# A change to a kernel

A Trainium2 kernel in raw Bass. Each change is traced through the code before it is run; then its result is given, and at the end why.

## The inputs

From the reference program:

~~~python
D_MODEL = 1024
BATCH = 1
SEQ = 512
DEPTH = 1
HEAD_DIM = 64
N_ATTN_HEADS = 8
N_KV_GROUPS = 2
HEADS_PER_GROUP = N_ATTN_HEADS // N_KV_GROUPS
ATTN_WIDTH = N_ATTN_HEADS * HEAD_DIM
CONV_WIDTH = D_MODEL - ATTN_WIDTH
KV_WIDTH = N_KV_GROUPS * HEAD_DIM
N_BRANCH = 3
CMP_BLOCK = 32
CMP_STRIDE = 16
CMP_HIDDEN = 4 * HEAD_DIM
SEL_BLOCK = 64
SEL_TOPK = 16
WINDOW = 512
Q_BLOCK = 128
CONV_K = 3
D_FF = 4 * D_MODEL
IN_WIDTH = ATTN_WIDTH + 6 * KV_WIDTH + N_BRANCH * N_ATTN_HEADS + 3 * CONV_WIDTH
EPS = 1e-6
NEG = -1e30
FORCE_BONUS = 1e4
CHUNK = 64
N_MOD = 6
M_HEADS = 4
M_QK_DIM = 128
M_V_DIM = 256
M_QK_WIDTH = M_HEADS * M_QK_DIM
M_V_WIDTH = M_HEADS * M_V_DIM
CONV_WIDTH_2 = 4
A_HEADS = 8
Q_LORA = 384
KV_LORA = 256
QK_NOPE = 128
QK_ROPE = 64
V_HEAD = 128
A_V_WIDTH = A_HEADS * V_HEAD
ROPE_THETA = 10000.0
N_BRANCHES = 2
IN_SIZES = (M_QK_WIDTH, M_QK_WIDTH, M_V_WIDTH, M_V_WIDTH, M_HEADS, M_HEADS,
            Q_LORA, KV_LORA, QK_ROPE, N_BRANCHES * D_MODEL)
def setup_inputs(seed=0):
    out = dict(first_inputs(seed))
    for name, value in second_inputs(seed + 1).items():
        if name != "x":
            out[name + "_2"] = value
    return out
def setup_inputs(seed=0):
    import zlib
    import numpy as np
    out = dict(_drawn_inputs(seed))
    spreads = {}
    factors = {'g_q': 7.37,
     'g_k': 8.0,
     'b_cmp1': 8.0,
     'b_cmp2': 7.417,
     'g_out': 3.832,
     'g_ffn_norm': 3.667,
     'mod_b_2': 4.92,
     'norm1_g_2': 8.0,
     'conv_w_2': 2.841,
     'conv_b_2': 200.0,
     'igate_b_2': 200.0,
     'fgate_b_2': 7.639,
     'q_norm_g_2': 8.0,
     'kv_norm_g_2': 8.0,
     'w_uq_2': 4.741,
     'norm2_g_2': 7.352,
     'b_group_2': 7.872,
     'b_router_2': 26.764,
     'final_norm_g_2': 21.048}
    for name, (base, spread) in spreads.items():
        noise = np.random.default_rng([zlib.crc32(name.encode()), seed]).standard_normal(out[name].shape)
        drawn = base * np.exp(spread * noise) if base else spread * noise
        out[name] = __import__('jax').numpy.asarray(drawn.astype(out[name].dtype))
    for name, factor in factors.items():
        out[name] = (out[name] * factor).astype(out[name].dtype)
    return out
~~~

## The kernel

This version passes the check below. Parts that the changes do not touch are left out, as marked.

~~~python
from contextlib import ExitStack
import concourse.bass as bass
import numpy as np
from concourse import mybir
F32 = mybir.dt.float32
F32R = mybir.dt.float32r
I32 = mybir.dt.int32
ALU = mybir.AluOpType
ACT = mybir.ActivationFunctionType
AX = mybir.AxisListType
P = 128
T = 512
D = 1024
NT = T // P
KT = D // P
PC = 256
PIECE = KT * PC
# ... lines 18 to 35 left out
NE = 32
NEG_ = 4
EG = NE // NEG_
BS = 64
OVER = 16
NBLK = NE + OVER
AHEAD = 4
WE = 3 * PIECE
NSLOT = 6
WS = 4
# ... lines 46 to 63 left out
    at, out = 0, {}
# ... lines 65 to 69 left out
PAR = columns([("g_mix", 8), ("g_ffn", 8), ("g_out", 8), ("g_q", 1), ("g_k", 3), ("b_cmp1", 4), ("pe", 32),
               ("conv_w", 12), ("w_cmp2", 256), ("b_cmp2", 128), ("c", 8), ("mod_b", 48)])
PAR2 = columns([("g_1", 8), ("g_2", 8), ("conv_w2", 32), ("conv_b2", 8), ("g_cq", 3), ("g_ckv", 2), ("b_if", 8), ("b_gr", 36)])
TAB3 = columns([("dec", 32), ("iota", NBLK), ("thr", 8), ("tok", 2 * NT), ("iota_r", BS), ("iota_b", NBLK + 2), ("final_g", D)])
TAB3_N = TAB3["final_g"][0]
SMW = columns([("gl", KT * 24)])
SMW2 = columns([("if", KT * 8), ("gr", KT * 36)])
TAB2 = columns([("cos", NT * 32), ("sin", NT * 32), ("causal", T), ("chunk", T)])
CON = columns([("ident", P), ("tri", P), ("one", 1), ("mhalf", 1)])
# ... lines 79 to 81 left out
def plan_groups():
# ... lines 83 to 110 left out
                g += [("mod", m, "v")]
                m += 1
# ... lines 113 to 119 stand in the diff
    g += [("crow", h, "v") for h in range(MH)]
    g += [("vm", t, "a") for t in range(8)]
# ... lines 122 to 134 left out
    g += [("yaT", i, "v") for i in range(8)]
    for j in range(4):
# ... lines 137 to 146 stand in the diff
GRING = 3
def last_groups():
# ... lines 149 to 178 left out
def build(nc, x, wp, par_d, con_d, smw_d, bias_d, par2_d, smw2_d, tab2_d, tab3_d, wexp, out):
    with ExitStack() as ctx:
        def sb(name, n, dt=F32):
            return ctx.enter_context(nc.sbuf_tensor(name, [P, n], dt))
        sems = {}
        def S(name):
            if name not in sems:
                sems[name] = ctx.enter_context(nc.semaphore(name))
            return sems[name]
        X = sb("X", NT * D)
        raw = sb("raw", 2 * PIECE)
        par = sb("par", PAR["_"][1])
        con = sb("con", CON["_"][1])
        smh, sml = sb("smh", SMW2["_"][1], F32R), sb("sml", SMW2["_"][1], F32R)
        st = sb("st", 384)
# ... lines 194 to 199 stand in the diff
                return dense.enter_context(nc.sbuf_tensor(name, [P, n], dt))
            wh, wl = part("wh", 2 * PIECE), part("wl", 2 * PIECE)
# ... lines 202 to 204 left out
        dn_h, gu_h, dn_l = sb("dn_h", PIECE), sb("gu_h", 2 * PIECE), sb("dn_l", PIECE)
        gu_y, dn_y = sb("gu_y", 2 * PIECE), [sb(f"dn_y{i}", PIECE) for i in range(2)]
        smw = arena[:, 0:SMW["_"][1]]
        smw2 = arena[:, 0:SMW2["_"][1]]
        x_spill = nc.dram_tensor("x_spill", (P, NT * D), F32).ap()
        Xv = X[:, :].rearrange("p (t n) -> p t n", t=NT)
        def AR(a, n):
            return arena[:, a:a + n]
        def cols(t, table, name):
            a, b = table[name]
            return t[:, a:b]
        ident = cols(con, CON, "ident")
        one = cols(con, CON, "one")
# ... lines 218 to 222 left out
        Oat = Zq
# ... lines 224 to 230 stand in the diff
        pTc = csv.rearrange("p (r n) -> p r n", r=2)
# ... lines 232 to 259 left out
        Hhv, Hlv = (t[:, :].rearrange("p (k n) -> p k n", k=KT) for t in (Hh, Hl))
# ... lines 261 to 266 left out
        def small(n):
            nst[0] += n
            assert nst[0] <= 384
            return st[:, nst[0] - n:nst[0]]
# ... lines 271 to 288 left out
        modv = modc.rearrange("p (m k) -> p m k", m=6)
        nst[0] = 64
        ss2, ms2, rstd2 = small(NT), small(NT), small(NT)
        aff1, aff2 = small(KT), small(KT)
# ... lines 293 to 297 left out
        cc_ = small(16).rearrange("p (t n) -> p t n", t=NT)
        nm, emn, den, rr = small(16), small(16), small(16), small(16)
# ... lines 300 to 305 stand in the diff
        To = AR(4096, 4096).rearrange("p (t n) -> p t n", t=NT)
# ... lines 307 to 334 left out
        g1row = AR(4096, 1024)
# ... lines 336 to 342 stand in the diff
        g2row = AR(13312, 512)
        yb = AR(13824, D).rearrange("p (u n) -> p u n", u=2)
        tab3 = AR(14848, TAB3_N)
        at = [14848 + TAB3_N]
        final_g = gu_w[0][:, 0:D]
        def AT(n):
            at[0] += n
            assert at[0] <= 18560
            return AR(at[0] - n, n)
        def v3(n):
            return AT(NT * n).rearrange("p (t n) -> p t n", t=NT)
        Lg, gsh, gex, okey = v3(36), v3(4), v3(4), v3(4)
        oh_g, insh, key8, oh1, oh2, d2 = v3(4), v3(8), v3(8), v3(8), v3(8), v3(8)
# ... lines 356 to 362 stand in the diff
        ps64 = AT(32)
        own64 = AT(32)
        cmpe = AT(OVER)
        bexpf = AT(OVER)
        dst_r, dst_b = AT(8), AT(8)
        dst_ri = AT(8).bitcast(I32)
        place = AR(12288, 8 * BS).rearrange("p (c n) -> p c n", c=8)
        block_tok = AR(12288 + 8 * BS, 8 * (NBLK + 2)).rearrange("p (c n) -> p c n", c=8)
# ... lines 371 to 377 stand in the diff
        idxc, idxp = AT(WS).bitcast(I32), AT(WS).bitcast(I32)
        nblkf = AT(1)
        nblk_i = AT(1).bitcast(I32)
        actf = AT(2 * P).rearrange("p (u n) -> p u n", u=2)
        tanhg, acth = (raw[BS:P, n:n + 512].rearrange("p (u n) -> p u n", u=2) for n in (0, 512))
        xg = raw[:, :].rearrange("p (u n) -> p u n", u=WS)
# ... lines 384 to 386 left out
        SA = [ctx.enter_context(nc.psum_tensor(f"SA{i}", [P, 512], F32)) for i in range(2)]
        PB = [ctx.enter_context(nc.psum_tensor(f"PB{i}", [P, 512], F32)) for i in range(2)]
        OB = ctx.enter_context(nc.psum_tensor("OB", [P, 512], F32))
        SPL = {p: n for n, p in enumerate(split_pieces())}
        ORDER = all_pieces()
        def wait_group(eng, what, i):
            eng.wait_ge(S("group_filled"), GIDX[what, i] + 1)
            return G[GIDX[what, i] % GRING]
        def free_group(ins, what, i):
            ins.then_inc(S("bank_freed_" + GROUPS[GIDX[what, i]][2]), 1)
        def wait_freed(eng, what, i):
            e, n = freed_count(GIDX[what, i])
            eng.wait_ge(S("bank_freed_" + e), n)
# ... lines 400 to 436 left out
        def _(sp):
            def expert_gu(b):
                sp.dma_start(wgu[b % NSLOT], wexp[b, :, 0:2 * PIECE]).then_inc(S(f"gu_loaded{b % NSLOT}"), 16)
            def expert_dn(b):
                sp.dma_start(wdn[b % NSLOT], wexp[b, :, 2 * PIECE:WE]).then_inc(S(f"down_loaded{b % NSLOT}"), 16)
# ... lines 442 to 446 left out
            for n, p in enumerate(ORDER):
# ... lines 448 to 459 left out
                slot, loaded, _ = raw_slot(p)
                sp.dma_start(slot, wp[n]).then_inc(loaded, 16)
# ... lines 462 to 469 stand in the diff
                if p == ("vm", 0):
# ... lines 471 to 481 left out
                if p == ("wout", 0):
                    sp.wait_ge(S("values_summed"), A0 + len(aunits))
                    sp.dma_start(X[:, :], x_spill).then_inc(S("x_back"), 16)
                if n == 1:
                    sp.wait_ge(S("sml_done"), 1)
                    sp.dma_start(AR(0, BIAS["_"][1]), bias_d).then_inc(S("bias_loaded"), 16)
            wait_freed(sp, "ba", 7)
            sp.dma_start(tab3, tab3_d[:, 0:TAB3_N]).then_inc(S("tab3_loaded"), 16)
            expert_gu(1)
            expert_dn(1)
            expert_dn(2)
# ... lines 493 to 509 stand in the diff
                sp.wait_ge(S("y_ready"), b + 1)
                expert_dn(b + NSLOT)
            sp.wait_ge(S("bexp_ready"), 1)
            blocks = sp.value_load(nblk_i[0:1, :], min_val=0, max_val=OVER)
            with sp.Fori(0, OVER // WS) as i:
                for v in range(WS):
                    with sp.If(WS * i + v < blocks):
                        e = sp.value_load(bexp_i[0:1, bass.ds(WS * i + v, 1)], min_val=0, max_val=NE - 1)
                        s, _ = over_slot(v)
                        sp.wait_ge(S("up_ready"), NE - WS + WS * i + v + 1)
                        sp.dma_start(wgu[s].rearrange("p (o n) -> p o n", o=1),
                                     wexp[bass.ds(e, 1), :, 0:2 * PIECE].rearrange("o p n -> p o n")).then_inc(S(f"gu_loaded{s}"), 16)
                        sp.wait_ge(S("y_ready"), NE - WS + WS * i + v + 1)
# ... lines 523 to 534 left out
        def _(pool):
            c = [0]
            def own(ins):
                c[0] += 1
                ins.then_inc(S("pool_step"), 1)
                pool.wait_ge(S("pool_step"), c[0])
# ... lines 541 to 548 left out
            sp_list = split_pieces()
# ... lines 550 to 554 left out
            pool.tensor_tensor(sml[:, 0:SMW["_"][1]], smw, smh[:, 0:SMW["_"][1]].bitcast(F32), ALU.subtract).then_inc(S("sml_done"), 1)
# ... lines 556 to 579 left out
            pool.wait_ge(S("ss_x"), 2)
            pool.wait_ge(S("ss_last"), 2)
            rstd_of(rstd, ms, ss, NT, D).then_inc(S("rstd_x"), 1)
# ... lines 583 to 585 left out
            pool.wait_ge(S("ss_x"), 3)
# ... lines 587 to 593 stand in the diff
            low(sp_list[NC3])
# ... lines 595 to 598 left out
            for p in sp_list[NC3 + 1:]:
                low(p)
# ... lines 601 to 609 stand in the diff
                pool.indirect_dma_start(xg[0:BS, v, :], None, xn_rows, bass.IndirectOffsetOnAxis(ap=index, axis=0),
                                        bounds_check=T - 1, oob_is_err=False).then_inc(S(f"xg_loaded{v}"), 16)
            def scatter(u, index):
                pool.indirect_dma_start(y_rows, bass.IndirectOffsetOnAxis(ap=index, axis=0), yb[:, u, :], None,
                                        bounds_check=4 * T - 1, oob_is_err=False).then_inc(S(f"y_stored{u}"), 16)
# ... lines 615 to 623 left out
            pool.wait_ge(S("bexp_ready"), 1)
# ... lines 625 to 648 left out
        def _(act):
            c = [0]
            def own(ins):
                c[0] += 1
                ins.then_inc(S("act_step"), 1)
                act.wait_ge(S("act_step"), c[0])
            sp_list = split_pieces()
            def high(s):
                if s >= len(sp_list):
                    return
                if s >= 2:
                    wait_used(act, sp_list[s - 2])
                act.activation(wh[:, split_slot(s)], wait_raw(act, sp_list[s]), ACT.Copy).then_inc(S("high_split"), 1)
            def squares(n, junk, sums, updates):
                for t in range(NT - 1):
                    if n == 0:
                        act.wait_ge(S(f"x_loaded{t}"), 16)
                    elif t % 2 == 0:
                        wait_freed(act, *updates[t // 2])
                    ins = act.activation(junk[:, t, :], Xv[:, t, :], ACT.Square, accum_out=sums[:, t:t + 1])
                ins.then_inc(S("ss_x"), 1)
            def norm_rows(n, dst, factor):
                act.wait_ge(S("rstd_x"), n + 1)
                for t in (1, 2):
                    act.activation(dst[:, t, :], Xv[:, t, :], ACT.Copy, scale=factor[:, t:t + 1]).then_inc(S("rows_normed"), 1)
# ... lines 674 to 736 left out
            def unit(u):
# ... lines 738 to 740 left out
                act.activation(SP[:, u % 2, 0:nk], SP[:, u % 2, 0:nk], ACT.Exp, scale=-1.0, bias=nmax[:, u % 2:u % 2 + 1],
                               accum_out=rsum[:, ((u // 8) % 2) * 8 + h:((u // 8) % 2) * 8 + h + 1]).then_inc(S("probs_ready"), 1)
# ... lines 743 to 781 left out
            for r in range(FQ):
                for j in range(4):
                    high(s)
                    s += 1
                    for f in range(2):
# ... lines 787 to 794 left out
                        act.activation(Yhv[:, 2 * j + f, :], frelu[:, i % 2, :], ACT.Square).then_inc(S("ffn_high"), 1)
# ... lines 796 to 798 left out
            NB1 = len(first_pieces()) + len(ffn_pieces())
# ... lines 800 to 807 stand in the diff
                act.activation(Hhv[:, f, :], b[:, :], ACT.Identity, scale=aff1[:, f:f + 1], bias=modv[:, 0, f:f + 1]).then_inc(S("h2_high"), 1)
            for i in range(8):
# ... lines 810 to 818 left out
                if i >= 1:
                    act.wait_ge(S("conv2_done"), i)
                    act.activation(cth[:, (i - 1) % 2, :], cacc[:, (i - 1) % 2, :], ACT.Tanh, scale=0.5).then_inc(S("conv2_tanh"), 1)
# ... lines 822 to 899 left out
            def aunit(u):
# ... lines 901 to 903 left out
                act.activation(SP3[:, u % 2, 0:nk], SP3[:, u % 2, 0:nk], ACT.Exp, scale=-1.0, bias=nmax2[:, u % 2:u % 2 + 1],
                               accum_out=rsum2[:, (q % 2) * 8 + h:(q % 2) * 8 + h + 1]).then_inc(S("probs_ready"), 1)
            for t in range(len(aunits) + 4):
                if t < len(aunits):
                    aunit(t)
                if t >= 11 and (t - 11) % 8 == 0:
                    q = (t - 11) // 8
                    for i in range(2):
                        b = wait_group(act, "yaT", 2 * q + i)
                        act.activation(Yhv[:, 4 * i:4 * i + 4, q * P:(q + 1) * P], b[:, :].rearrange("p (f n) -> p f n", f=4), ACT.Copy).then_inc(S("yaT_high"), 1)
# ... lines 914 to 924 left out
            for f in range(KT):
                act.wait_ge(S("merged_done"), f + 1)
                act.activation(Hhv[:, f, :], merged[:, f, :], ACT.Copy).then_inc(S("merged_high"), 1)
# ... lines 928 to 945 stand in the diff
            act.activation(e2, m2, ACT.Exp).then_inc(S("second_exp"), 1)
            def turned_copy(b):
# ... lines 948 to 950 left out
                act.activation(actf[:, b % 2, :], AB[b % 2][:, 0:2 * BS], ACT.Copy).then_inc(S("act_copied"), 1)
            for b in range(NE):
# ... lines 953 to 957 left out
                act.activation(tanhg[:, b % 2, :], GU[b % 2][0:BS, 0:256], ACT.Tanh, scale=0.5).then_inc(S("tanh_ready"), 1)
# ... lines 959 to 975 left out
        def _(dve):
            c = [0]
            def own(ins):
                c[0] += 1
                ins.then_inc(S("dve_step"), 1)
                dve.wait_ge(S("dve_step"), c[0])
            def square_last(dst, sums, *update):
                if update:
                    wait_freed(dve, *update)
                else:
                    for t in (0, NT - 1):
                        dve.wait_ge(S(f"x_loaded{t}"), 16)
                dve.tensor_tensor_reduce(dst[:, NT - 1, :], Xv[:, NT - 1, :], Xv[:, NT - 1, :], 1.0, 0.0, ALU.mult, ALU.add,
                                         sums[:, NT - 1:NT]).then_inc(S("ss_last"), 1)
            def norm_rows(n, dst, factor):
                dve.wait_ge(S("rstd_x"), n + 1)
                for t in (0, 3):
                    dve.tensor_scalar(dst[:, t, :], Xv[:, t, :], factor[:, t:t + 1], None, ALU.mult).then_inc(S("rows_normed"), 1)
# ... lines 994 to 1287 left out
                        m += 1
# ... lines 1289 to 1295 stand in the diff
            dve.wait_ge(S("aff_ready"), 1)
            norm_rows(2, hraw2, rstd2)
# ... lines 1298 to 1306 left out
            b = wait_group(dve, "ifT", 0)
            free_group(dve.tensor_tensor(ifr, b[:, 0:32].rearrange("p (t n) -> p t n", t=NT),
                                         cols(par, PAR2, "b_if").unsqueeze(1).to_broadcast([P, NT, 8]), ALU.add), "ifT", 0)
            wait_freed(dve, "ifT", 0)
# ... lines 1311 to 1316 stand in the diff
                dve.wait_ge(S("conv2_tanh"), i + 1)
# ... lines 1318 to 1421 left out
            for t in range(NT):
                b = wait_group(dve, "qr", t)
                bx = b[:, :].rearrange("p (h n) -> p h n", h=8)
                dst = qrr[:, t, :].rearrange("p (h n) -> p h n", h=8)
# ... lines 1426 to 1472 left out
            def merged_low(f):
                dve.wait_ge(S("merged_high"), f + 1)
                dve.tensor_tensor(Hlv[:, f, :], merged[:, f, :], Hhv[:, f, :].bitcast(F32), ALU.subtract).then_inc(S("merged_low"), 1)
            for i in range(8):
# ... lines 1477 to 1483 left out
                wait_freed(dve, "ba", i)
# ... lines 1485 to 1525 stand in the diff
            first_of(oh_g, okey, gsh, 4)
            own(dve.tensor_tensor(ing4.rearrange("p (t e g) -> p t e g", t=NT, e=EG), Lg[:, :, 4:36].rearrange("p t (g e) -> p t e g", g=NEG_),
# ... lines 1528 to 1533 left out
            dve.tensor_reduce(m2.unsqueeze(2), d2, AX.X, ALU.max).then_inc(S("second_ready"), 1)
            dve.wait_ge(S("second_ready"), 1)
            own(dve.tensor_tensor(d2, d2, bc(m2, EG), ALU.subtract))
# ... lines 1537 to 1576 stand in the diff
            own(dve.tensor_tensor(Sl, Sl, Tmp, ALU.add))
            own(dve.tensor_tensor(Sl, Sl, ps64.unsqueeze(1).to_broadcast([P, NT, 32]), ALU.add))
# ... lines 1579 to 1587 left out
            own(dve.tensor_tensor(block_tok, block_tok, second.unsqueeze(2).to_broadcast([P, 8, NBLK + 2]), ALU.mult))
# ... lines 1589 to 1601 stand in the diff
                dve.wait_ge(S("xt_ready"), b + 1)
                dve.tensor_tensor(xgT[:, u, :, :], XT[u][:, :].rearrange("p (k n) -> p k n", k=KT), a2b, ALU.mult).then_inc(S("xt_scaled"), 1)
                dve.wait_ge(S("xt_scaled"), b + 1)
                dve.tensor_tensor(xgT[:, u, :, :], xgT[:, u, :, :], s2b, ALU.add).then_inc(S("xgT_ready"), 1)
            def gated(b, u):
                dve.wait_ge(S("tanh_ready"), b + 1)
                dve.scalar_tensor_tensor(acth[:, u, :], tanhg[:, u, :], 1.0, GU[u][0:BS, 0:256], ALU.add, ALU.mult).then_inc(S("tanh_free"), 1)
                dve.wait_ge(S("tanh_free"), b + 1)
                dve.tensor_tensor(acth[:, u, :], acth[:, u, :], GU[u][BS:2 * BS, 0:256], ALU.mult).then_inc(S("act_whole"), 1)
# ... lines 1611 to 1649 left out
        def _(pe):
            done = [0]
            def group(what, i):
                n = GIDX[what, i]
                assert n == done[0], (what, i, n, done[0])
                done[0] += 1
                if n >= GRING:
                    e, k = freed_count(n - GRING)
                    pe.wait_ge(S("bank_freed_" + e), k)
                return G[n % GRING]
            def filled(ins):
                ins.then_inc(S("group_filled"), 1)
# ... lines 1662 to 1670 left out
            def rows(what, p, act=None, kts=range(KT), names=None, ready=None):
                h, l = act or (Hhv, Hlv)
                a, b = (w.rearrange("p (k n) -> p k n", n=PC) for w in weights(p))
                for tp in range(2):
                    bank = group(what, names[tp] if names else tp)
                    for j in range(2):
                        t = 2 * tp + j
                        for k in kts:
                            if ready is not None and tp == j == 0:
                                pe.wait_ge(S("ffn_sq"), ready + k + 1)
                            ins = split3(bank[:, j * PC:(j + 1) * PC], (h[:, k, t * P:(t + 1) * P], l[:, k, t * P:(t + 1) * P]),
                                         (a[:, k, :], b[:, k, :]), k == kts[0], k == kts[-1])
                    filled(ins)
            def transposes(what, i, srcs, width=P, parts=P):
                bank = group(what, i)
                for j, s in enumerate(srcs):
                    ins = pe.transpose(bank[:, j * width:(j + 1) * width] if parts == P else bank[:, j * parts:(j + 1) * parts], s, ident[0:parts, 0:parts])
                filled(ins)
# ... lines 1689 to 1693 left out
            def narrow(what, lo, n, source):
                bank = group(what, 0)
                a, b = (w[:, lo:lo + KT * n].rearrange("p (k n) -> p k n", k=KT) for w in (smh, sml))
                for k in range(KT):
                    wait_freed(pe, source, k)
                    ins = split3(bank[0:n, :], (a[:, k, :], b[:, k, :]), (Hhv[:, k, :], Hlv[:, k, :]), k == 0, k == KT - 1)
                filled(ins)
            def narrow_turned(what, src, n):
                wait_freed(pe, what, 0)
                bank = group(what + "T", 0)
                for t in range(NT):
                    ins = pe.transpose(bank[:, t * n:(t + 1) * n], src[:, t * P:(t + 1) * P], ident[0:n, 0:n])
                filled(ins)
# ... lines 1707 to 1799 left out
            def turned(u):
                ty, q, h = units[u]
                pe.wait_ge(S("probs_ready"), u + 1)
                if u >= 2:
                    pe.wait_ge(S("pt_copied"), u - 1)
                for k in range(q + 1):
                    ins = pe.transpose(PB[u % 2][:, k * P:(k + 1) * P], SP[:, u % 2, k * P:(k + 1) * P], ident)
                ins.then_inc(S("probs_transposed"), 1)
# ... lines 1808 to 1897 left out
            pe.wait_ge(S("sml_done"), 2)
# ... lines 1899 to 1909 left out
            for j in range(4):
# ... lines 1911 to 1916 stand in the diff
            tri = cols(con, CON, "tri")
# ... lines 1918 to 1955 left out
            def c3_third(t):
# ... lines 1957 to 1963 left out
                for jj, k in steps[(0, 6, 11)[part]:(6, 11, 16)[part]]:
                    tt = 2 * tp + jj
# ... lines 1966 to 2000 left out
            for i in range(8):
                t, half = divmod(i, 2)
# ... lines 2003 to 2053 left out
            for i in range(2):
                bank = group("g1r", i)
# ... lines 2056 to 2083 stand in the diff
            pe.matmul(bank[:, 0:32], nbc[0:32, :].to_broadcast([32, P]), triex[0:32, :], start=True, stop=True)
# ... lines 2085 to 2100 stand in the diff
                    for j in range(2):
                        ins = pe.matmul(GU[u][BS * j:BS * j + BS, 0:256], xgT[:, u, k, :], wg[:, j, k, :], start=k == 0, stop=k == KT - 1)
# ... lines 2103 to 2115 left out
            def act_turned(u, first):
                for f in range(2):
                    args = AB[u][:, f * BS:(f + 1) * BS], acth[:, u, f * P:(f + 1) * P], ident[BS:P, BS:P]
# ... lines 2119 to 2124 stand in the diff
                act_turned(b % 2, pe.transpose)
                if b + 3 < NE + 2:
                    rows_of(b + 3)
                pe.wait_ge(S(f"down_loaded{b % NSLOT}"), slot_count(b))
# ... lines 2129 to 2132 left out
            def rows_of(b):
                pe.wait_ge(S(f"xg_loaded{b % AHEAD}"), xg_count(b))
# ... lines 2135 to 2186 left out
    second = {"qk": 0, "vm": 1024, "om": 2048, "gm": 3784, "ga": 4808}
# ... lines 2188 to 2220 left out
    par = [_col(inp[n][0]) for n in ("g_mix_norm", "g_ffn_norm", "g_out")]
# ... lines 2222 to 2233 left out
    con = [np.eye(P), np.triu(np.ones((P, P))), np.ones((P, 1)), np.full((P, 1), -0.5)]
# ... lines 2235 to 2237 left out
    tok = np.arange(T).reshape(NT, P).T
# ... lines 2239 to 2246 left out
    bias = [a.reshape(P, -1) for a in (alibi, cmpb, seen)]
# ... lines 2248 to 2252 left out
    par, par2 = _parameters(inputs)
    con, bias, tab2 = _constants()
    dense, w_in_2 = _kxn(inputs["w_in"][0][:, 1280:1304]), inputs["w_in_2"][0]
    route = np.concatenate([inputs["w_group_2"][0], inputs["w_router_2"][0]], 1)
    tab3 = np.concatenate([_rows(np.arange(32, 0, -1)), _rows(np.arange(NBLK)), _rows(BS * np.arange(8) + 1),
                           np.arange(T).reshape(NT, P).T, np.arange(T).reshape(NT, P).T, _rows(np.arange(BS)),
                           _rows(BS * np.arange(NBLK + 2)), _rows(inputs["final_norm_g_2"])], 1, dtype=np.float32)
# ... lines 2260 to 2278 left out
~~~

## The check

Each version is built for the chip and then run in the instruction-level simulator with its race detector on. The run must end, and the outputs must be finite and agree with the reference within bounds. A version can fail by a data race, a semaphore race, a deadlock, NaN or inf, wrong values, a read of memory that it has not written, or a refusal by the build. The simulator fills memory that was never written with NaN and refuses most reads of bytes that still belong to an earlier tile. The race detector takes semaphore waits and drains, with what follows from them, as order. Queue order serves between TensorE's matmuls and transposes, except in the row-tile case below; on another engine it does not order a compute instruction's write after an earlier compute instruction's read, whatever the distance. It also counts as data races, when nothing orders them, two engines on one PSUM bank and 32-partition quadrant, reads included; two matmuls from different row tiles of one tiling mode into one bank and quadrant; and two Pool instructions in which different Q7 cores both read or both write the same 16 partitions, the cores being counted from each operand's start partition. A wait on an engine's compute instruction covers its earlier compute instructions. Most reads of SBUF or PSUM bytes last written under another tensor's name are refused, padding included.

## Change 1, to the kernel above

~~~diff
--- before.py
+++ after.py
@@ -113,7 +113,7 @@
     g += [("h2", f, "v") for f in range(KT)]
     g += [("if", 0, "v")]
     g += [("qk", f, "a") for f in range(2)]
-    g += [("ifT", 0, "v")]
+    g += [("ifT", 0, "v"), ("lb", 0, "v")]
     g += [("qk", f, "a") for f in range(2, 8)]
     g += [("om", t, "a") for t in range(8)]
     g += [("cum", 0, "v")]
@@ -137,10 +137,11 @@
         g += [("ga", 2 * j + f, "a") for f in range(2)]
         g += [("ba", 2 * j + f, "v") for f in range(2)]
     g += [("g1r", i, "a") for i in range(2)]
+    g += [("g2r", i, "a") for i in range(2)]
     g += [("wout", i, "v") for i in range(8)]
-    g += [("g2r", i, "a") for i in range(2)]
-    g += [("h3", f, "v") for f in range(KT)]
-    g += [("gr", 0, "v"), ("grT", 0, "v"), ("cnt", 0, "v"), ("rank", 0, "v"), ("pstart", 0, "v"), ("bexp", 0, "v"), ("slots", 0, "v")]
+    g += [("xT", n, "v" if n in (5, 7) else "a") for n in range(2 * NT)]
+    g += [("gr", 0, "v"), ("grT", 0, "v")]
+    g += [("cnt", 0, "v"), ("rank", 0, "v"), ("pstart", 0, "v"), ("slots", 0, "v")]
     return g
 GROUPS = plan_groups()
 GIDX = {(w, i): n for n, (w, i, _) in enumerate(GROUPS)}
@@ -194,6 +195,9 @@
         with ExitStack() as early:
             early.enter_context(nc.sbuf_tensor("below_keys", [P, 12416], F32))
             keys = early.enter_context(nc.sbuf_tensor("keys", [P, 4096], F32R))
+        with ExitStack() as late:
+            late.enter_context(nc.sbuf_tensor("below_route", [P, 13824], F32))
+            route = late.enter_context(nc.sbuf_tensor("route", [P, 258], F32R))
         arena = sb("arena", 18560)
         with ExitStack() as dense:
             def part(name, n, dt=F32R):
@@ -224,7 +228,6 @@
         Zk = AR(7296, 2048).rearrange("p (t n) -> p t n", t=NT)
         gl_rows = AR(10368, 512)[0:24, :]
         if_rows = AR(17536, 512)[0:8, :]
-        gr_rows = AR(12288, 512)[0:36, :]
         Zv = AR(9344, 1024).rearrange("p (t s n) -> p t s n", t=NT, s=2)
         cpre = AR(16512, 512)[0:62, :]
         csv, cpv = gu_y[:, 2048:3072], gu_y[:, 3072:4096]
@@ -300,6 +303,10 @@
         ssc, msc, rsc = small(8), small(8), small(8)
         xpad_done = small(1)
         ssc_done = small(1)
+        lbias = small(36)
+        wgr = par[:, 160:160 + KT * 36].rearrange("p (k n) -> p k n", k=KT)
+        xT = gu_h[:, :].rearrange("p (k n) -> p k n", k=KT)
+        gr_rows = AR(12288, 256)
         rsum2, nmax2, rinv = small(16), small(2), small(16)
         hraw2 = AR(8192, 4096).rearrange("p (t n) -> p t n", t=NT)
         qkT = AR(0, 4096).rearrange("p (f n) -> p f n", f=8)
@@ -336,7 +343,8 @@
         wtmp = AR(5120, 1024).rearrange("p (r n) -> p r n", r=2)
         xn_rows = nc.dram_tensor("xn_rows", (T, D), F32).ap()
         y_rows = nc.dram_tensor("y_rows", (2 * T * 2, D // 2), F32).ap()
-        hraw3 = AR(0, 4096).rearrange("p (t n) -> p t n", t=NT)
+        xn = raw[:, :].rearrange("p (t n) -> p t n", t=NT)
+        tri_r, one_r, Aa = route[:, 0:P], route[:, P:P + 2], route[:, P + 2:2 * P + 2].rearrange("p (t n) -> p t n", t=NT)
         wgu = [AR(3 * PIECE, 2 * PIECE), gu_y[:, :], gu_w[0][:, :], gu_w[1][:, :], AR(PIECE, 2 * PIECE), gu_h[:, :]]
         wdn = [AR(5 * PIECE, PIECE), dn_y[0][:, :], dn_y[1][:, :], AR(0, PIECE), dn_h[:, :], dn_l[:, :]]
         xgT = AR(12288, 1024).rearrange("p (u k n) -> p u k n", u=2, k=KT)
@@ -356,7 +364,7 @@
         gmx, gsum, pg, km, m1, m2, e2, w1c, w2c = (AT(NT) for _ in range(9))
         slots = AT(8)
         ing4 = AT(NT * 32)
-        A1, A2, Aa, Sl, Tmp = v3(32), v3(32), v3(32), v3(32), v3(32)
+        A1, A2, Sl, Tmp = v3(32), v3(32), v3(32), v3(32)
         cntc, nbc, pend = AT(1), AT(1), AT(1)
         nb8 = AT(8)
         triex = AT(32)
@@ -371,7 +379,7 @@
         bexp_i = AT(OVER).bitcast(I32)
         slot_i = AT(NBLK + AHEAD).bitcast(I32)
         pair_i = AT(NBLK + AHEAD).bitcast(I32)
-        pair_f, none_f, slot_f = (AT(NBLK + AHEAD) for _ in range(3))
+        slot_f = AT(NBLK + AHEAD)
         second = AT(8)
         half_of = AT(1)
         dst_i = AT(8).bitcast(I32)
@@ -462,8 +470,8 @@
                 if p == ("qk", 0):
                     wait_freed(sp, "mod", MOD_PIECES - 1)
                     wait_group(sp, "down", 0)
-                    sp.dma_start(par[:, 0:PAR2["_"][1]], par2_d).then_inc(S("par2_loaded"), 16)
-                    sp.dma_start(smw2, smw2_d).then_inc(S("smw2_loaded"), 16)
+                    sp.dma_start(par[:, 0:PAR2["_"][1]], par2_d).then_inc(S("second_tables_loaded"), 16)
+                    sp.dma_start(smw2, smw2_d).then_inc(S("second_tables_loaded"), 16)
                 if p == ("om", 0):
                     sp.wait_ge(S("rows_normed"), 3 * NT)
                     sp.dma_start(x_spill, X[:, :]).then_inc(S("x_spilled"), 16)
@@ -493,17 +501,14 @@
             wait_group(sp, "wout", 7)
             expert_gu(2)
             expert_gu(3)
-            sp.wait_ge(S("rows_normed"), 4 * NT)
-            sp.dma_start(xn_rows.rearrange("(t p) n -> p t n", p=P), hraw3).then_inc(S("xn_stored"), 16)
-            sp.wait_ge(S("xn_stored"), 16)
-            wait_group(sp, "h3", KT - 1)
             wait_freed(sp, "wout", 7)
             expert_gu(4)
-            expert_dn(3)
+            sp.wait_ge(S("rows_normed"), 4 * NT)
+            sp.dma_start(xn_rows.rearrange("(t p) n -> p t n", p=P), xn).then_inc(S("xn_stored"), 16)
+            for b in range(3, NSLOT):
+                expert_dn(b)
             wait_group(sp, "gr", 0)
-            expert_dn(4)
             expert_gu(5)
-            expert_dn(5)
             for b in range(NE - NSLOT):
                 sp.wait_ge(S("up_ready"), b + 1)
                 expert_gu(b + NSLOT)
@@ -587,7 +592,7 @@
             pool.wait_ge(S("ss_last"), 3)
             rstd_of(rstd2, ms2, ss2, NT, D).then_inc(S("rstd_x"), 1)
             pool.wait_ge(S("smh_done"), 2)
-            pool.tensor_tensor(sml[:, :], smw2, smh[:, :].bitcast(F32), ALU.subtract).then_inc(S("sml_done"), 1)
+            pool.tensor_tensor(sml[:, 0:SMW2["gr"][0]], smw2[:, 0:SMW2["gr"][0]], smh[:, 0:SMW2["gr"][0]].bitcast(F32), ALU.subtract).then_inc(S("sml_done"), 1)
             NC3 = NB1 + 15
             for p in sp_list[NB1:NC3]:
                 low(p)
@@ -601,9 +606,6 @@
             pool.wait_ge(S("ss_x"), 4)
             pool.wait_ge(S("ss_last"), 4)
             rstd_of(rstd2, ms2, ss2, NT, D).then_inc(S("rstd_x"), 1)
-            pool.wait_ge(S("high_split"), len(sp_list))
-            pool.memset(xg[0:BS, :, :], 0.0).then_inc(S("xg_zeroed"), 1)
-            pool.wait_ge(S("xg_zeroed"), 1)
             pool.wait_ge(S("slot_idx_ready"), 1)
             pool.wait_ge(S("xn_stored"), 16)
             def gather(v, index):
@@ -800,8 +802,8 @@
             assert s == NB1 + 1
             squares(2, hraw2, ss2, [("down", 30), ("down", 31)])
             norm_rows(2, hraw2, rstd2)
-            act.wait_ge(S("smw2_loaded"), 16)
-            act.activation(smh[:, :], smw2, ACT.Copy).then_inc(S("smh_done"), 1)
+            act.wait_ge(S("second_tables_loaded"), 32)
+            act.activation(smh[:, 0:SMW2["gr"][0]], smw2[:, 0:SMW2["gr"][0]], ACT.Copy).then_inc(S("smh_done"), 1)
             act.wait_ge(S("aff_ready"), 1)
             for f in range(KT):
                 b = wait_group(act, "h2", f)
@@ -928,18 +930,27 @@
             for i in range(2):
                 b = wait_group(act, "g1r", i)
                 free_group(act.activation(g1row[:, i * 512:(i + 1) * 512], b[:, :], ACT.Copy, scale=0.5), "g1r", i)
-            while s < len(sp_list):
-                high(s)
-                s += 1
-            squares(3, hraw3, ss2, [("wout", 6), ("wout", 7)])
             for i in range(2):
                 b = wait_group(act, "g2r", i)
                 r = slice(BS * i, BS * i + BS)
                 free_group(act.activation(g2row[r, :], b[r, :], ACT.Copy, scale=0.5), "g2r", i)
-            norm_rows(3, hraw3, rstd2)
-            for f in range(KT):
-                b = wait_group(act, "h3", f)
-                act.activation(Hhv[:, f, :], b[:, :], ACT.Identity, scale=aff2[:, f:f + 1], bias=modv[:, 3, f:f + 1]).then_inc(S("h3_high"), 1)
+            while s < len(sp_list):
+                high(s)
+                s += 1
+            def turned(n):
+                t, half = divmod(n, 2)
+                b = wait_group(act, "xT", n)
+                free_group(act.activation(xT[:, 4 * half:4 * half + 4, t * P:(t + 1) * P], b[:, :].rearrange("p (f n) -> p f n", f=4), ACT.Copy), "xT", n)
+            wait_freed(act, "wout", 6)
+            for t in range(2):
+                act.activation(xn[:, t, :], Xv[:, t, :], ACT.Square, accum_out=ss2[:, t:t + 1])
+            for n in range(5):
+                turned(n)
+            act.activation(xn[:, 2, :], Xv[:, 2, :], ACT.Square, accum_out=ss2[:, 2:3]).then_inc(S("ss_x"), 1)
+            turned(6)
+            act.wait_ge(S("rstd_x"), 4)
+            for t in range(NT):
+                act.activation(xn[:, t, :], Xv[:, t, :], ACT.Copy, scale=rstd2[:, t:t + 1]).then_inc(S("rows_normed"), 1)
             act.wait_ge(S("group_shifted"), 1)
             act.activation(gex, gsh, ACT.Exp).then_inc(S("group_exp"), 1)
             act.wait_ge(S("second_ready"), 1)
@@ -1289,7 +1300,7 @@
             square_last(hraw2, ss2, "down", 31)
             dve.wait_ge(S("ffn_high"), 32)
             own(dve.memset(xpad, 0.0))
-            dve.wait_ge(S("par2_loaded"), 16)
+            dve.wait_ge(S("second_tables_loaded"), 32)
             wait_freed(dve, "mod", MOD_PIECES - 1)
             own(dve.scalar_tensor_tensor(aff1, modv[:, 1, :], 1.0, cols(par, PAR2, "g_1"), ALU.add, ALU.mult))
             dve.scalar_tensor_tensor(aff2, modv[:, 4, :], 1.0, cols(par, PAR2, "g_2"), ALU.add, ALU.mult).then_inc(S("aff_ready"), 1)
@@ -1311,6 +1322,9 @@
             dve.scalar_tensor_tensor(fabs, ifr[:, :, 4:8], -1.0, ifr[:, :, 4:8], ALU.mult, ALU.max).then_inc(S("fabs_ready"), 1)
             own(dve.tensor_scalar(lf, ifr[:, :, 4:8], 0.0, None, ALU.min))
             dve.memset(xpad_done, 0.0).then_inc(S("xpad_zeroed"), 1)
+            dve.tensor_tensor(wgr, smw2[:, SMW2["gr"][0]:SMW2["gr"][1]].rearrange("p (k n) -> p k n", k=KT), aff2.unsqueeze(2).to_broadcast([P, KT, 36]), ALU.mult)
+            b = wait_group(dve, "lb", 0)
+            free_group(dve.tensor_tensor(lbias, b[:, 0:36], cols(par, PAR2, "b_gr"), ALU.add), "lb", 0)
             w4 = cols(par, PAR2, "conv_w2").rearrange("p (f k) -> p f k", k=4)
             b4 = cols(par, PAR2, "conv_b2")
             def silu_of(i):
@@ -1485,41 +1499,47 @@
                 dve.tensor_tensor(merged[:, i, :], merged[:, i, :], tba[:, i % 2, :], ALU.add).then_inc(S("merged_done"), 1)
             for f in (6, 7):
                 merged_low(f)
+            def routing_tables():
+                dve.wait_ge(S("tab3_loaded"), 16)
+                dve.tensor_copy(tri_r, cols(con, CON, "tri"))
+                dve.tensor_copy(one_r, one.to_broadcast([P, 2]))
+                dve.tensor_scalar(second[:, 0:4], cols(tab3, TAB3, "tok")[:, 0:4], -8.0 * T, None, ALU.add)
+                dve.tensor_scalar(second[:, 4:8], cols(tab3, TAB3, "tok")[:, 4:8], -7.0 * T, None, ALU.add)
+                dve.memset(half_of[0:BS, :], 16.0 * T)
+                dve.memset(half_of[BS:P, :], 16.0 * T + 1)
+                dve.memset(slot_i.bitcast(F32), float(T))
+                dve.tensor_tensor(triex[0:32, :], cols(con, CON, "tri")[0:32, 0:32], ident[0:32, 0:32], ALU.subtract)
             wait_freed(dve, "g1r", 1)
             dve.wait_ge(S("x_back"), 16)
             for j in range(4):
                 for tp in range(2):
                     i = 2 * j + tp
+                    if i == 2:
+                        routing_tables()
                     b = wait_group(dve, "wout", i)
                     w = wtmp[:, i % 2, :].rearrange("p (t n) -> p t n", t=2)
                     own(dve.tensor_tensor(w, b[:, :].rearrange("p (t n) -> p t n", t=2),
                                           g1row[:, j * PC:(j + 1) * PC].unsqueeze(1).to_broadcast([P, 2, PC]), ALU.mult))
                     xs = Xv[:, 2 * tp:2 * tp + 2, j * PC:(j + 1) * PC]
                     free_group(dve.tensor_tensor(xs, xs, w, ALU.add), "wout", i)
-            square_last(hraw3, ss2, "wout", 7)
-            norm_rows(3, hraw3, rstd2)
-            dve.wait_ge(S("tab3_loaded"), 16)
-            ftmp3 = xgT.rearrange("p u k n -> p u (k n)")
-            for f in range(KT):
-                b = wait_group(dve, "h3", f)
-                dve.wait_ge(S("h3_high"), f + 1)
-                own(dve.tensor_scalar(ftmp3[:, f % 2, :], b[:, :], aff2[:, f:f + 1], modv[:, 3, f:f + 1], ALU.mult, ALU.add))
-                free_group(dve.tensor_tensor(Hlv[:, f, :], ftmp3[:, f % 2, :], Hhv[:, f, :].bitcast(F32), ALU.subtract), "h3", f)
+            square_last(xn, ss2, "wout", 7)
+            for n in (5, 7):
+                b = wait_group(dve, "xT", n)
+                free_group(dve.tensor_copy(xT[:, 4:8, (n // 2) * P:(n // 2 + 1) * P], b[:, :].rearrange("p (f n) -> p f n", f=4)), "xT", n)
             def bc(a, n):
                 return a.unsqueeze(2).to_broadcast([P, NT, n])
             dec = cols(tab3, TAB3, "dec")
             def first_of(dst, key, x, n):
-                own(dve.tensor_scalar(key, x, 0.0, None, ALU.is_ge))
-                own(dve.tensor_tensor(key, key, dec[:, 32 - n:32].unsqueeze(1).to_broadcast([P, NT, n]), ALU.mult))
+                own(dve.scalar_tensor_tensor(key, x, 0.0, dec[:, 32 - n:32].unsqueeze(1).to_broadcast([P, NT, n]), ALU.is_ge, ALU.mult))
                 own(dve.tensor_reduce(km.unsqueeze(2), key, AX.X, ALU.max))
                 own(dve.tensor_tensor(dst, key, bc(km, n), ALU.is_equal))
-            wait_freed(dve, "h3", KT - 1)
+            dve.wait_ge(S("rstd_x"), 4)
             b = wait_group(dve, "gr", 0)
-            free_group(dve.tensor_copy(gr_rows, b[0:36, :]), "gr", 0)
+            free_group(dve.tensor_copy(gr_rows[0:100, :], b[0:100, 0:256]), "gr", 0)
             b = wait_group(dve, "grT", 0)
-            free_group(dve.tensor_tensor(Lg, b[:, 0:144].rearrange("p (t n) -> p t n", t=NT),
-                                         cols(par, PAR2, "b_gr").unsqueeze(1).to_broadcast([P, NT, 36]), ALU.add), "grT", 0)
+            free_group(dve.tensor_tensor(Lg, b[:, 0:NT * 36].rearrange("p (t n) -> p t n", t=NT), rstd2.unsqueeze(2).to_broadcast([P, NT, 36]), ALU.mult), "grT", 0)
             wait_freed(dve, "grT", 0)
+            own(dve.tensor_tensor(Lg, Lg, lbias.unsqueeze(1).to_broadcast([P, NT, 36]), ALU.add))
             own(dve.tensor_reduce(gmx.unsqueeze(2), Lg[:, :, 0:4], AX.X, ALU.max))
             dve.tensor_tensor(gsh, Lg[:, :, 0:4], bc(gmx, 4), ALU.subtract).then_inc(S("group_shifted"), 1)
             dve.wait_ge(S("group_shifted"), 1)
@@ -1537,40 +1557,18 @@
             first_of(oh2, key8, d2, EG)
             for A, oh in ((A1, oh1), (A2, oh2)):
                 own(dve.tensor_tensor(A.rearrange("p t (g e) -> p t g e", g=NEG_), bc4(oh_g), oh.unsqueeze(2).to_broadcast([P, NT, NEG_, EG]), ALU.mult))
-            own(dve.tensor_scalar(second[:, 0:4], cols(tab3, TAB3, "tok")[:, 0:4], 1.0, None, ALU.add))
-            own(dve.tensor_scalar(second[:, 4:8], cols(tab3, TAB3, "tok")[:, 4:8], 1.0 + T, None, ALU.add))
-            own(dve.memset(half_of[0:BS, :], -2.0))
-            own(dve.memset(half_of[BS:P, :], -1.0))
-            own(dve.memset(pair_f, 0.0))
-            own(dve.tensor_tensor(triex[0:32, :], cols(con, CON, "tri")[0:32, 0:32], ident[0:32, 0:32], ALU.subtract))
             dve.tensor_tensor(Aa, A1, A2, ALU.add).then_inc(S("assigned"), 1)
-            dve.wait_ge(S("assigned"), 1)
-            dve.wait_ge(S("group_exp"), 1)
-            own(dve.tensor_reduce(gsum.unsqueeze(2), gex, AX.X, ALU.add))
-            own(dve.reciprocal(pg, gsum))
-            dve.wait_ge(S("second_exp"), 1)
-            own(dve.tensor_scalar(gsum, e2, 1.0, None, ALU.add))
-            own(dve.reciprocal(gsum, gsum))
-            own(dve.tensor_tensor(w1c, pg, gsum, ALU.mult))
-            own(dve.tensor_tensor(w2c, w1c, e2, ALU.mult))
             b = wait_group(dve, "cnt", 0)
             free_group(dve.tensor_copy(cntc[0:32, :], b[0:32, 0:1]), "cnt", 0)
             wait_freed(dve, "cnt", 0)
             own(dve.tensor_scalar(nb8[0:32, :], cols(tab3, TAB3, "thr")[0:32, :], cntc[0:32, :], None, ALU.is_le))
             dve.tensor_reduce(nbc[0:32, :], nb8[0:32, 1:8], AX.X, ALU.add).then_inc(S("nb_ready"), 1)
             b = wait_group(dve, "rank", 0)
-            free_group(dve.tensor_tensor(Sl, b[:, 0:128].rearrange("p (t n) -> p t n", t=NT), Aa, ALU.subtract), "rank", 0)
+            free_group(dve.tensor_tensor(Sl, b[:, 0:128].rearrange("p (t n) -> p t n", t=NT), Aa.bitcast(F32), ALU.subtract), "rank", 0)
             b = wait_group(dve, "pstart", 0)
             own(dve.tensor_scalar(ps64, b[:, 0:32], float(BS), float((NE - 1) * BS), ALU.mult, ALU.add))
-            own(dve.tensor_copy(nblkf, b[:, 33:34]))
+            dve.tensor_copy(nblkf, b[:, 33:34])
             free_group(dve.tensor_copy(pend[0:32, :], b[0:32, 32:33]), "pstart", 0)
-            wait_freed(dve, "pstart", 0)
-            dve.tensor_scalar(cmpe[0:32, :], cols(tab3, TAB3, "iota")[0:32, 0:OVER], pend[0:32, :], None, ALU.is_ge).then_inc(S("ended_ready"), 1)
-            b = wait_group(dve, "bexp", 0)
-            free_group(dve.tensor_scalar(bexpf, b[:, 0:OVER], float(NE - 1), None, ALU.min), "bexp", 0)
-            wait_freed(dve, "bexp", 0)
-            own(dve.tensor_copy(nblk_i, nblkf))
-            dve.tensor_copy(bexp_i[:, :], bexpf).then_inc(S("bexp_ready"), 1)
             own(dve.tensor_tensor(own64, cols(tab3, TAB3, "iota_b")[:, 0:NE], ps64, ALU.subtract))
             own(dve.tensor_scalar(Tmp, Sl, float(BS), None, ALU.is_lt))
             own(dve.tensor_tensor(Tmp, Tmp, own64.unsqueeze(1).to_broadcast([P, NT, 32]), ALU.mult))
@@ -1589,13 +1587,23 @@
             dve.tensor_tensor(place, cols(tab3, TAB3, "iota_r").unsqueeze(1).to_broadcast([P, 8, BS]),
                               dst_r.unsqueeze(2).to_broadcast([P, 8, BS]), ALU.is_equal).then_inc(S("places_ready"), 1)
             b = wait_group(dve, "slots", 0)
-            own(dve.tensor_copy(pair_f[:, 0:NBLK + 2], b[:, 0:NBLK + 2]))
-            own(dve.tensor_scalar(none_f, pair_f, 0.0, 16.0 * T, ALU.is_equal, ALU.mult))
-            own(dve.tensor_scalar(slot_f, pair_f, T + 0.5, -float(T), ALU.is_gt, ALU.mult))
-            own(dve.tensor_tensor(slot_f, slot_f, none_f, ALU.add))
-            own(dve.scalar_tensor_tensor(slot_i, pair_f, -1.0, slot_f, ALU.add, ALU.add))
-            own(dve.tensor_scalar(pair_f, pair_f, 2.0, half_of, ALU.mult, ALU.add))
-            dve.tensor_tensor(pair_i, pair_f, none_f, ALU.add).then_inc(S("slot_idx_ready"), 1)
+            own(dve.tensor_scalar(slot_f[:, 0:NBLK + 2], b[:, 0:NBLK + 2], -7.0 * T, -float(T), ALU.is_ge, ALU.mult))
+            dve.scalar_tensor_tensor(slot_i[:, 0:NBLK + 2], b[:, 0:NBLK + 2], 8.0 * T, slot_f[:, 0:NBLK + 2], ALU.add, ALU.add).then_inc(S("slot_idx_ready"), 1)
+            free_group(dve.tensor_scalar(pair_i[:, 0:NBLK + 2], b[:, 0:NBLK + 2], 2.0, half_of, ALU.mult, ALU.add), "slots", 0)
+            wait_freed(dve, "slots", 0)
+            dve.tensor_scalar(cmpe[0:32, :], cols(tab3, TAB3, "iota")[0:32, 0:OVER], pend[0:32, :], None, ALU.is_ge).then_inc(S("ended_ready"), 1)
+            dve.wait_ge(S("group_exp"), 1)
+            own(dve.tensor_reduce(gsum.unsqueeze(2), gex, AX.X, ALU.add))
+            own(dve.reciprocal(pg, gsum))
+            dve.wait_ge(S("second_exp"), 1)
+            own(dve.tensor_scalar(gsum, e2, 1.0, None, ALU.add))
+            own(dve.reciprocal(gsum, gsum))
+            own(dve.tensor_tensor(w1c, pg, gsum, ALU.mult))
+            own(dve.tensor_tensor(w2c, w1c, e2, ALU.mult))
+            own(dve.tensor_copy(nblk_i, nblkf))
+            dve.wait_ge(S("ended_summed"), 1)
+            own(dve.tensor_scalar(bexpf, OB[:, 0:OVER], float(NE - 1), None, ALU.min))
+            dve.tensor_copy(bexp_i[:, :], bexpf).then_inc(S("bexp_ready"), 1)
             a2b = aff2.unsqueeze(2).to_broadcast([P, KT, BS])
             s2b = modv[:, 3, :].unsqueeze(2).to_broadcast([P, KT, BS])
             def scale_shift(b, u):
@@ -1911,6 +1919,11 @@
                 features("qk", ("qk", j), 2 * j)
                 if j == 0:
                     narrow_turned("if", if_rows, 8)
+                    bank = group("lb", 0)
+                    for k in range(KT):
+                        ins = pe.matmul(bank[:, 0:36], modv[:, 3, k:k + 1].to_broadcast([P, P]),
+                                        smw2[:, SMW2["gr"][0] + 36 * k:SMW2["gr"][0] + 36 * k + 36], start=k == 0, stop=k == KT - 1)
+                    filled(ins)
             for j in range(4):
                 rows("om", ("om", j), names=[2 * j, 2 * j + 1])
             pe.wait_ge(S("lf_ready"), 1)
@@ -2056,28 +2069,45 @@
                 for k in range(4):
                     ins = pe.matmul(bank[:, k * P:(k + 1) * P], modv[:, 2, 4 * i + k:4 * i + k + 1].to_broadcast([P, P]), ident, start=True, stop=True)
                 filled(ins)
-            pe.wait_ge(S("merged_low"), KT)
-            for j in range(4):
-                rows("wout", ("wout", j), names=[2 * j, 2 * j + 1])
             for i in range(2):
                 bank = group("g2r", i)
                 for k in range(4):
                     ins = pe.matmul(bank[:, k * P:(k + 1) * P], modv[:, 5, 4 * i + k:4 * i + k + 1].to_broadcast([P, P]), ident, start=True, stop=True)
                 filled(ins)
-            pe.wait_ge(S("rows_normed"), 4 * NT)
-            for f in range(KT):
-                transposes("h3", f, [hraw3[:, t, f * P:(f + 1) * P] for t in range(NT)])
-            narrow("gr", SMW2["gr"][0], 36, "h3")
-            narrow_turned("gr", gr_rows, 36)
+            pe.wait_ge(S("merged_low"), KT)
+            for j in range(4):
+                rows("wout", ("wout", j), names=[2 * j, 2 * j + 1])
+            def token_turned(t):
+                for half in range(2):
+                    transposes("xT", 2 * t + half, [Xv[:, t, (4 * half + f) * P:(4 * half + f + 1) * P] for f in range(4)])
+            wait_freed(pe, "wout", 6)
+            token_turned(0)
+            token_turned(1)
+            wait_freed(pe, "wout", 7)
+            token_turned(2)
+            token_turned(3)
+            for n in (5, 6, 7):
+                wait_freed(pe, "xT", n)
+            bank = group("gr", 0)
+            for k in range(KT):
+                for j in range(2):
+                    ins = pe.matmul(bank[64 * j:64 * j + 36, 0:256], wgr[:, k, :], xT[:, k, 256 * j:256 * j + 256], start=k == 0, stop=k == KT - 1)
+            filled(ins)
+            wait_freed(pe, "gr", 0)
+            bank = group("grT", 0)
+            for t in range(NT):
+                r = slice(64 * (t // 2), 64 * (t // 2) + 36)
+                ins = pe.transpose(bank[:, t * 36:(t + 1) * 36], gr_rows[r, (t % 2) * P:(t % 2 + 1) * P], ident[r, r])
+            filled(ins)
             pe.wait_ge(S("assigned"), 1)
             bank = group("cnt", 0)
             for t in range(NT):
-                ins = pe.matmul(bank[0:32, 0:1], Aa[:, t, :], one, start=t == 0, stop=t == NT - 1)
+                ins = pe.matmul(bank[0:32, 0:2], Aa[:, t, :], one_r, start=t == 0, stop=t == NT - 1)
             filled(ins)
             bank = group("rank", 0)
             for t in range(NT):
                 for k in range(t + 1):
-                    ins = pe.matmul(bank[:, 32 * t:32 * t + 32], tri if k == t else one.to_broadcast([P, P]), Aa[:, k, :], start=k == 0, stop=k == t)
+                    ins = pe.matmul(bank[:, 32 * t:32 * t + 32], tri_r if k == t else one_r[:, 0:1].to_broadcast([P, P]), Aa[:, k, :], start=k == 0, stop=k == t)
             filled(ins)
             pe.wait_ge(S("nb_ready"), 1)
             bank = group("pstart", 0)
@@ -2085,16 +2115,15 @@
             pe.matmul(bank[0:32, 32:33], tri[0:32, 0:32], nbc[0:32, :], start=True, stop=True)
             ins = pe.matmul(bank[:, 33:34], one[0:32, :].to_broadcast([32, P]), nbc[0:32, :], start=True, stop=True)
             filled(ins)
-            pe.wait_ge(S("ended_ready"), 1)
-            bank = group("bexp", 0)
-            filled(pe.matmul(bank[:, 0:OVER], one[0:32, :].to_broadcast([32, P]), cmpe[0:32, :], start=True, stop=True))
             pe.wait_ge(S("places_ready"), 1)
             bank = group("slots", 0)
             for c in range(8):
                 for u in range(2):
                     ins = pe.matmul(bank[BS * u:BS * u + BS, 0:NBLK + 2], place[:, c, :], block_tok[:, c, :], start=c == 0, stop=c == 7)
             filled(ins)
-            pe.wait_ge(S("slot_idx_ready"), 1)
+            pe.wait_ge(S("ended_ready"), 1)
+            pe.matmul(OB[:, 0:OVER], one[0:32, :].to_broadcast([32, P]), cmpe[0:32, :], start=True, stop=True).then_inc(S("ended_summed"), 1)
+            wait_freed(pe, "slots", 0)
             def gate_up(b, u, s):
                 wg = wgu[s].rearrange("p (j k n) -> p j k n", j=2, k=KT)
                 for k in range(KT):
@@ -2119,6 +2148,8 @@
                     ins = first(*args) if f == 0 else pe.transpose(*args)
                 ins.then_inc(S("act_turned"), 1)
             def turn_and_down(b):
+                if b == 1:
+                    pe.wait_ge(S("bexp_ready"), 1)
                 pe.wait_ge(S("act_whole"), b + 1)
                 if b >= 2:
                     pe.wait_ge(S("act_copied"), b - 1)
~~~

### Trace

Step 1. The hunks in order.
- plan_groups: "lb" after "ifT"; "g2r" before "wout"; eight "xT" groups replace "h3"; "bexp" dropped.
- Tensor `route` (258 F32R columns) after 13824 columns, beside `arena`.
- Old `gr_rows` dropped. New views: `lbias`, `wgr` (par columns 160 to 448), `xT` (gu_h), `gr_rows = AR(12288, 256)`.
- hraw3 becomes `xn` (raw); `tri_r, one_r, Aa` go in route.
- `Aa` leaves v3; `pair_f, none_f` are dropped.
- SP: one semaphore for both second tables; expert loads reordered.
- Pool: sml only for "if"; the xg memset is removed.
- ACT: smh only for "if"; g2row earlier; squares and transposed copies interleaved.
- DVE: wgr, lbias, routing_tables, xT copies, a new gr copy, rstd scaling, reordered routing, bexp from OB.
- PE: the lb matmuls, xT transposes, gr on two column halves, grT from two partition ranges, F32R counts, OB in place of the bexp group.

Step 2. Shared load semaphore. Both DMAs add 16 to `second_tables_loaded`. ACT and DVE wait for 32, which only two complete loads can give. No partial count is used, so this closes.

Step 3. "lb" and the ring of three. With "if" at n, the order is qk0 n+1, qk1 n+2, ifT n+3, lb n+4. ifT takes the bank of "if", and lb takes the bank of qk0. Could DVE block before qk0 is freed? DVE raises `xpad_zeroed` before `wait_group(dve, "lb", 0)`, so an ACT copy into xpad would not depend on lb. ACT's copy lines are left out; no cycle appears in the printed lines.

Step 4. smw2 is read later than before, by PE (lb) and DVE (wgr). It occupies arena 0 to 352 and shares bytes with qkT. SILU follows on DVE after the lb wait, through `conv2_tanh`, which comes after `conv2_done`. If the left-out silu_of lines are the writers of qkT, they follow both reads. For the load, PE waits `sml_done` at 2, which follows smh_done and the wait for 32.

Step 5. wgr: PAR2 sums to 8+8+32+8+3+2+8+36 = 105 columns, so 160 to 448 lies clear of it, and par has 516 columns. wgr carries no increment, but the lbias instruction behind it on DVE does, and PE later waits on larger bank_freed_v counts. The write is covered.

Step 6. xn over raw. ACT's first square waits `wait_freed(act, "wout", 6)`. That group needed the low and high halves of the last wout weights, so the splits' reads of raw are over. The later ACT rewrite of xn follows `rstd_x` 4, which follows ss_x 4 and ss_last 4. The store waits rows_normed 16; Pool's gather waits xn_stored 16. The removed memset leaves finite xn values in rows that an out-of-bounds index skips, written under the same name raw.

Step 7. Transposes of Xv. Group wout 6 is j=3, tp=0, so freeing it finishes tokens 0 and 1; wout 7 finishes 2 and 3. PE waits for each. xT groups 0 to 4 and 6 are freed by ACT, 5 and 7 by DVE, in ring order. `expert_gu(5)` reuses gu_h only after gr 0 is filled, so xT has been read.

Step 8. gr matmuls. Lines: `bank[64 * j:64 * j + 36, 0:256], wgr[:, k, :], xT[...]`. The contraction is the full 128 partitions, so there is no row tiling. j=0 writes partitions 0 to 35 (quadrants 0, 1) and j=1 writes 64 to 99 (quadrants 2, 3). The PSUM page of the Trainium skill clears has_written bits per bank and written quadrants, so the second start does not disturb the first sum. k=0 starts both, k=7 ends both.

Step 9. The DVE copy `gr_rows[0:100, :]` from `b[0:100, 0:256]` also reads partitions 36 to 63, which this group does not write. Can they be NaN? The ring bank held full 128-partition xT transposes before, so the data is stale but finite. The transposes below skip those rows.

Step 10. grT. Lines:
`r = slice(64 * (t // 2), 64 * (t // 2) + 36)`
`ins = pe.transpose(bank[:, t * 36:(t + 1) * 36], gr_rows[r, ...], ident[r, r])`
- t=0: r = 0:36, output columns 0 to 35, all 128 partitions.
- t=1: r = 0:36, columns 36 to 71.
- t=2: r = 64:100, columns 72 to 107.
- t=3: r = 64:100, columns 108 to 143.
A contraction of 36 rows occupies a 64-row tile. The operands start at partition 0 for t=0, 1 and at 64 for t=2, 3, so the row tiles are 0 and 64. All four outputs lie in one PSUM bank and cover all four quadrants. Is something between t=1 and t=2? There is no wait in the loop; the sole increment is `filled(ins)` after t=3. The only waits, `wait_freed(pe, "gr", 0)` and group's ring wait, come before t=0. Disjoint columns do not help: the Trainium skill's PSUM page says different row tiles may not access the same bank at once and that software must synchronise them, and that such writes raise a collision. The check excludes row tiles from queue order and names this pair a race. This pair is unordered on every schedule.

Step 11. Did the earlier kernel have this? `narrow_turned("gr", gr_rows, 36)` took sources from partitions 0 to 35 for all t, hence one row tile. In act_turned the sources all start at partition 64 and the bank is AB[u], again one row tile in that helper. The two-range source is new.

Step 12. Counting. `Aa` is F32R, and `bank[0:32, 0:2]` uses one_r with two columns; only column 0 is read. Rank subtracts `Aa.bitcast(F32)`. tri_r and one_r are written in routing_tables, before "assigned", so PE's wait covers them. Route's bytes alias yb at 13824, written only for later blocks.

Step 13. Slot arithmetic, T=512. A first choice gives tok−4096, a second tok−3584, an empty slot 0. slot: tok−4096 is below −3584, so slot = tok; for a second choice −512+4096−3584+tok = tok; empty gives 3584, out of bounds. pair: 2·tok, or 2·tok+1024; empty gives 8192, out of bounds. The tail of slot_i holds the bits of 512.0, a huge integer. Values hold.

Step 14. bexp through OB: PE waits ended_ready and raises ended_summed; DVE waits for it. Pool and SP wait bexp_ready, and PE waits for it at b == 1. All are reachable without a cycle.

Step 15. Weighing. No refusal or deadlock was found; the left-out lines leave the small() total and some arena lifetimes unseen. The certain fault is step 10: transposes t=1 and t=2 write one bank and the same quadrants from row tiles 0 and 64 with nothing between them. The race detector is expected to report this before any values are compared. The forecast is a data race on the grT bank.

Verdict before the run: it fails with a data race (chance of passing: 8 in 100).

### Result

The version failed with a data race.

~~~text
PsumBankConflict: PSUM bank conflict (core 0): PE WRITE(G2) and the earlier PE WRITE(G2) both use PSUM bank 2, partitions 0-31, and nothing orders them: the earlier instruction is PE instruction #7530 and engine PE is only synchronized with PE instructions through #7528. PSUM collision: two Tensor Engine matmuls from different row tiles (stationary operands at SBUF partitions 0 and 64, tiling mode 64x128) write the same PSUM bank quadrant (partitions 0-127 and 0-127) without ordering. The PE array runs different row tiles of one tiling mode concurrently; on trn2 this is NRT error 1004 (PSUM_COLLISION) at 4 or more fp32 columns per matmul and silently wrong sums at 1-2 columns.
Prior Instruction I-14713 :  PE Matmult out=[dt.float32@G2_set+36:[[512, 128], [1, 36]]] in=[dt.float32@con_set:[[258, 36], [1, 36]], dt.float32@arena_set+12416:[[18560, 36], [1, 128]]] start_tensor_calc=True stop_tensor_calc=True is_transpose=True tile_size=(64, 128) tile_position=(0, 0) 
Current Instruction I-14714 :  PE Matmult out=[dt.float32@G2_set+72:[[512, 128], [1, 36]]] in=[dt.float32@con_set+16576:[[258, 36], [1, 36]], dt.float32@arena_set+1200128:[[18560, 36], [1, 128]]] start_tensor_calc=True stop_tensor_calc=True is_transpose=True tile_size=(64, 128) tile_position=(64, 0) 
~~~

## Trying a fix

Step 10 found it: instructions I-14713 and I-14714 are the `grT` transposes t=1 (columns 36, row tile 0) and t=2 (columns 72, row tile 64) in `G2`. A completion wait between them is missing; with one, all four transposes keep their bank and DVE's read.

~~~diff
--- before.py
+++ after.py
@@ -2099,4 +2099,7 @@
                 r = slice(64 * (t // 2), 64 * (t // 2) + 36)
                 ins = pe.transpose(bank[:, t * 36:(t + 1) * 36], gr_rows[r, (t % 2) * P:(t % 2 + 1) * P], ident[r, r])
+                if t == 1:
+                    ins.then_inc(S("low_rows_turned"), 1)
+                    pe.wait_ge(S("low_rows_turned"), 1)
             filled(ins)
             pe.wait_ge(S("assigned"), 1)
~~~

The wait holds t=2 until t=1 has completed, and a wait on an instruction covers the earlier t=0, so no pair from tiles 0 and 64 stays unordered. It cannot deadlock, since the increment stands before it. The new semaphore is balanced by the change dropping more names than it adds in printed lines. The remaining risk is a later fault in the routing, the reused `OB` or the expert blocks that this race hid. Chance of passing: 77 in 100.

The patched version passed the check.

The patched version passed, so the wait cures the fault in the simulator (it was not run on a chip) and the check found no second fault behind it. It adds no more order than one shared bank needs. It gives up the overlap of the two row tiles: t=2 and t=3 start only after t=1 completes. The rest of the change stands, and the printed lines show no other place to mend.

## Why change 1 failed

The PSUM page of the Trainium skill decides the case: different row tiles may not write one PSUM bank and quadrant at the same time, and software has to order them. Before the change `narrow_turned` took all four sources from partition 0, so one row tile wrote the bank and queue order served.

A chip would be harmed: the page gives error 1004 at four or more fp32 columns, and each transpose writes 36 (not run).

The trace in hindsight. Step 10 decided it, and step 11 rightly found what protected the earlier kernel.

Recounted: 105 PAR2 columns, 516 par columns, smw2 to 352, the slot and pair values. Step 13 gives the pair values of partitions 0 to 63; from partition 64 on `half_of` adds one more, so an empty slot gives 8193 there, also out of bounds. Step 1's "beside `arena`" is loose: the `late` stack closes before `arena` is allocated, so `route` lies over arena columns from 13824, as step 12 says.

Step 3 left ACT's copy lines unseen, and step 4 said "if" of the left-out silu_of lines. Step 15's unseen small() total and arena lifetimes are borne out by the pass of the patched version, which keeps those layouts. That pass also bears out, in the simulator, steps 9 and 13: the copy over unwritten rows and the slot arithmetic stand there unchanged.

To carry over. When a change moves TensorE sources to different start partitions, so that matmuls or transposes fall in different row tiles of one tiling mode (here partitions 0 and 64 with 36 rows each), compare the row tile of each with the bank and quadrants that it writes. Two row tiles of one tiling mode that write one bank and quadrant need a wait or an explicit drain between them, or outputs that share no bank and quadrant.
